# A change to a kernel

A Trainium2 kernel in Tile for eight cores. Each change is traced through the code before it is run; then its result is given, and at the end why.

## The inputs

From the reference program:

~~~python
D_MODEL = 1024
BATCH = 1
SEQ = 512
DEPTH = 2
GRID_W = 64
CTX_LEN = 256
Q_BLOCK = 128
ROPE_THETA = 10000.0
EPS = 1e-6
N_MOD = 6
N_BRANCH = 3
CONV_DIM = 512
CONV_WIDTH = 31
MLA_HEADS = 8
MLA_Q_RANK = 384
MLA_KV_RANK = 256
MLA_NOPE = 64
MLA_ROPE = 32
MLA_V = 64
MLA_QK = MLA_NOPE + MLA_ROPE
GQA_HEADS = 8
GQA_KV_HEADS = 2
GQA_HEAD_DIM = 64
GQA_GROUP = GQA_HEADS // GQA_KV_HEADS
D_FF = 2816
FFN_CONV_WIDTH = 3
MLA_SCALE = MLA_QK ** -0.5
GQA_SCALE = GQA_HEAD_DIM ** -0.5
SECTION_WIDTHS = (2 * CONV_DIM, MLA_Q_RANK, MLA_KV_RANK, MLA_ROPE,
                  GQA_HEADS * GQA_HEAD_DIM, GQA_KV_HEADS * GQA_HEAD_DIM, GQA_KV_HEADS * GQA_HEAD_DIM,
                  N_BRANCH * D_MODEL)
IN_COLS = 2 * CONV_DIM + MLA_Q_RANK + MLA_KV_RANK + MLA_ROPE + (GQA_HEADS + 2 * GQA_KV_HEADS) * GQA_HEAD_DIM + N_BRANCH * D_MODEL
kernel_name = 'hybrid_conv_mla_gqa_dit_trunk'
~~~

The reference program's inputs, by name, type and shape, before any split over the cores:

~~~text
x: bfloat16 [1, 512, 1024]
c: bfloat16 [1, 1024]
ctx: bfloat16 [1, 256, 1024]
c_ctx: bfloat16 [1024]
w_mod: bfloat16 [2, 1024, 6144]
b_mod: bfloat16 [2, 6144]
g_norm1: bfloat16 [2, 1024]
g_norm2: bfloat16 [2, 1024]
w_in: bfloat16 [2, 1024, 5536]
b_gate: bfloat16 [2, 3072]
conv_dw_w: bfloat16 [2, 31, 512]
conv_dw_b: bfloat16 [2, 512]
conv_ln_g: bfloat16 [2, 512]
conv_ln_b: bfloat16 [2, 512]
w_conv_out: bfloat16 [2, 512, 1024]
g_q_a: bfloat16 [2, 384]
w_q_b: bfloat16 [2, 384, 768]
g_kv_a: bfloat16 [2, 256]
w_kv_b: bfloat16 [2, 256, 1024]
g_mla_q: bfloat16 [2, 96]
g_mla_k: bfloat16 [2, 96]
w_mla_o: bfloat16 [2, 512, 1024]
g_gqa_q: bfloat16 [2, 64]
g_gqa_k: bfloat16 [2, 64]
w_gqa_o: bfloat16 [2, 512, 1024]
w_out: bfloat16 [2, 1024, 1024]
w_up: bfloat16 [2, 1024, 5632]
ffn_dw_w: bfloat16 [2, 3, 5632]
ffn_dw_b: bfloat16 [2, 5632]
w_down: bfloat16 [2, 2816, 1024]
~~~

## The kernel

This version passes the check below.

~~~python
import ml_dtypes
import numpy as np
import concourse.bass as bass
from concourse import mybir
AF = mybir.ActivationFunctionType
ALU = mybir.AluOpType
AX = mybir.AxisListType
BF = mybir.dt.bfloat16
F32 = mybir.dt.float32
F16 = mybir.dt.float16
FR = mybir.dt.float32r
EIGHT = ("core_a", "core_b", "hbm")
EPS = 1e-6
FB = (128, 128, 96)
def input_shard_spec():
    last3 = (None, None, EIGHT)
    last2 = (None, EIGHT)
    return {
        "x": last3, "ctx": last3, "w_mod": last3, "b_mod": last2,
        "g_norm1": last2, "g_norm2": last2,
        "conv_dw_w": last3, "conv_dw_b": last2, "conv_ln_g": last2, "conv_ln_b": last2,
        "w_conv_out": last3,
        "w_mla_o": last3, "w_gqa_o": last3, "w_out": last3,
        "w_down": (None, EIGHT, None),
    }
def rope_tables(rot, rows, cols):
    nf = rot // 4
    inv = 1.0 / (10000.0 ** (np.arange(nf, dtype=np.float32) / nf))
    ar, ac = rows[:, None] * inv, cols[:, None] * inv
    ang = np.concatenate([ar, ar, ac, ac], axis=-1)
    return np.cos(ang).T, np.sin(ang).T
def build_consts():
    eye = np.eye(128, dtype=np.float32)
    sel = np.zeros((128, 2), np.float32)
    sel[0:64, 0] = 1.0
    sel[64:128, 1] = 1.0
    rows = np.repeat(np.arange(8), 64).astype(np.float32)
    cols = np.tile(np.arange(64), 8).astype(np.float32)
    own = np.zeros((8, 96, 192), np.float32)
    own[:, :32, 0:32] = 1.0
    own[:, :32, 64:128] = 1.0
    for rot, c0 in ((32, 0), (64, 64)):
        c, s = (a.T for a in rope_tables(rot, rows, cols))
        s = s.reshape(512, 2, 2, rot // 4) * np.array([-1.0, 1.0], np.float32)[None, None, :, None]
        own[:, 32:, c0:c0 + rot] = c.reshape(8, 64, rot)
        own[:, 32:, c0 + rot:c0 + 2 * rot] = s.reshape(8, 64, rot)
    return (np.concatenate([eye, sel], 1).astype(ml_dtypes.bfloat16), eye, own)
class Stream:
    def __init__(self, name, n, nt, cond):
        self.name, self.n, self.nt, self.cond = name, n, nt, cond
        self.nb = n // 128
        self.nh = n // 2
def kernel(tc, ins, outs):
    from contextlib import ExitStack
    with ExitStack() as es:
        K(tc, ins, outs, es).run()
class K:
    def __init__(self, tc, ins, outs, es):
        self.tc, self.nc, self.ins, self.outs = tc, tc.nc, ins, outs
        self.const = es.enter_context(tc.sbuf_pool(name="const", bufs=1))
        self.wp = es.enter_context(tc.sbuf_pool(name="wts", bufs=1))
        self.ex = es.enter_context(tc.sbuf_pool(name="exch", bufs=1))
        self.wk = es.enter_context(tc.sbuf_pool(name="work", bufs=1))
        self.wk2 = es.enter_context(tc.sbuf_pool(name="work2", bufs=2))
        self.wkb = es.enter_context(tc.sbuf_pool(name="workb", bufs=14))
        self.wkf = es.enter_context(tc.sbuf_pool(name="workf", bufs=8))
        self.pb = es.enter_context(tc.psum_pool(name="pbig", bufs=6))
        self.psm = es.enter_context(tc.psum_pool(name="psml", bufs=2))
        self.C = Stream("c", 256, 32, 1)
        self.X = Stream("x", 512, 64, 0)
        self.es = es
        self.nsem = 0
        self.dsts = {}
        self.view = {}
    def big(self, dtype=F32):
        return self.pb.tile([128, 512], F32, name="big")
    def small(self, dtype=F32, cols=512):
        return self.psm.tile([128, cols], dtype, name="sml")
    def dst(self, name, shape, dtype=F16):
        if name not in self.dsts:
            self.dsts[name] = self.ex.tile(shape, dtype, name=name)
        return self.dsts[name]
    def gather(self, out, in_, pat, rearr=False, sizes=None):
        cc = self.cc
        sem = cc.sems[self.nsem]
        self.nsem += 1
        kw = {"rearrange": pat, "sizes": sizes} if rearr else {"repeat": pat}
        inc = cc.remote_dma_broadcast_einops(out, in_, remote_sem=sem, **kw)
        cc.wait_inc(sem, inc, acquire=[out])
    def rsq(self, out, ssq, scale, n, P=128):
        nc = self.nc
        v = self.wk2.tile([128, 32], F32, name="rsqv")
        nc.vector.tensor_scalar(v[0:P, 0:n], ssq, scale, EPS, ALU.mult, ALU.add)
        nc.gpsimd.tensor_tensor(out, v[0:P, 0:n], self.nhalf[0:P, 0:n], ALU.pow)
    def setup(self):
        nc, ins, const = self.nc, self.ins, self.const
        self.pid = nc.sync.partition_id()
        c1n, eyen, ownn = build_consts()
        d1, de, self.do = (nc.inline_tensor(a, name=n) for a, n in ((c1n, "kc1"), (eyen, "kce"), (ownn, "kco")))
        self.c1 = const.tile([128, 130], BF, name="c1")
        nc.sync.dma_start(out=self.c1[:], in_=d1[:, :])
        self.ident = self.c1[:, 0:128]
        self.sel = const.tile([128, 2], F16, name="sel")
        nc.vector.tensor_copy(self.sel[:], self.c1[:, 128:130])
        self.selb = self.c1[:, 128:130]
        self.identh = const.tile([128, 128], F16, name="identh")
        nc.vector.tensor_copy(self.identh[:], self.ident)
        self.identf = const.tile([128, 128], F32, name="identf")
        nc.vector.tensor_copy(self.identf[:], self.ident)
        self.identr = const.tile([128, 128], FR, name="identr")
        nc.vector.tensor_copy(self.identr[:], self.ident)
        self.nhalf = const.tile([128, 32], F32, name="nhalf")
        nc.vector.memset(self.nhalf[:], -0.5)
        self.ones32 = const.tile([128, 1], F32, name="ones32")
        nc.vector.memset(self.ones32[:], 1.0)
        self.ones = const.tile([128, 1], BF, name="ones")
        nc.vector.memset(self.ones[:], 1.0)
        s1 = const.tile([32, 128], BF, name="s1")
        nc.sync.dma_start(out=s1[0:8, :], in_=ins["c"][0, :].rearrange("(k p) -> k p", p=128))
        nc.scalar.dma_start(out=s1[8:16, :], in_=ins["c_ctx"][:].rearrange("(k p) -> k p", p=128))
        nc.scalar.dma_start(out=s1[16:28, :], in_=ins["b_mod"][:, :].rearrange("l (k p) -> (l k) p", p=128))
        nc.scalar.dma_start(out=s1[28:30, :], in_=ins["g_norm1"][:, :])
        nc.scalar.dma_start(out=s1[30:32, :], in_=ins["g_norm2"][:, :])
        xin = self.wk.tile([128, 6, 128], BF, name="xin")
        nc.scalar.dma_start(out=xin[:, 0:2, :], in_=ins["ctx"][0].rearrange("(b p) c -> p b c", p=128))
        nc.scalar.dma_start(out=xin[:, 2:6, :], in_=ins["x"][0].rearrange("(b p) c -> p b c", p=128))
        self.wmod = {}
        self.plg = self.param_loads()
        next(self.plg)
        self.load_wmod(0, lambda: self.some_params(3))
        pt = self.small(BF, 1024)
        nc.tensor.transpose(pt[:, 0:32], s1[:, :], self.ident[0:32, 0:32])
        self.p1 = const.tile([128, 32], F32, name="p1")
        nc.vector.tensor_copy(self.p1[:], pt[:, 0:32])
        th = const.tile([128, 16], F32, name="thc")
        nc.scalar.activation(th[:], self.p1[:, 0:16], AF.Tanh, scale=0.5)
        sc = const.tile([128, 16], F32, name="scf")
        nc.vector.scalar_tensor_tensor(sc[:], th[:], 1.0, self.p1[:, 0:16], ALU.add, ALU.mult)
        self.sc = const.tile([128, 8, 2, 2], BF, name="sc")
        scv = sc[:].rearrange("p (s k) -> p k s", s=2)
        nc.vector.tensor_scalar(scv, scv, 0.5, None, ALU.mult)
        nc.vector.tensor_copy(self.sc[:, :, 0, :], scv)
        nc.vector.tensor_tensor(self.sc[:, :, 1, :], scv, self.sc[:, :, 0, :], ALU.subtract)
        self.xT = {}
        for S, b0 in ((self.C, 0), (self.X, 2)):
            px = self.small(BF, 1024)
            for b in range(S.nb):
                nc.tensor.transpose(px[:, b * 128:b * 128 + 128], xin[:, b0 + b, :], self.ident)
            xt = const.tile([128, S.n], F32, name="xT" + S.name)
            nc.vector.tensor_copy(xt[:], px[:, 0:S.n])
            self.xT[S.name] = xt
    def some_params(self, k):
        for _ in range(k):
            next(self.plg, None)
    def load_wmod(self, l, between=lambda: None):
        nc, ins = self.nc, self.ins
        w = self.wp.tile([128, 8, 768], BF, name="w_mod", tag="modup")
        if l:
            self.hold(w)
        src = ins["w_mod"][l].rearrange("(k p) c -> p k c", p=128)
        for k in range(0, 8, 2):
            nc.sync.dma_start(out=w[:, k:k + 2, :], in_=src[:, k:k + 2, :])
            between()
        self.wmod[l] = w
    def hold(self, tile):
        ap = tile[:]
        while len(ap.shape) > 2:
            ap = ap[:, 0]
        self.nc.gpsimd.memset(ap[0:1, 0:1], 0.0)
    def param_loads(self):
        nc, ins, const, pid = self.nc, self.ins, self.const, self.pid
        ld = nc.sync.dma_start
        self.s2 = s2 = const.tile([80, 128], BF, name="s2")
        nc.gpsimd.memset(s2[:], 0.0)
        self.s3 = s3 = const.tile([32, 128], BF, name="s3")
        nc.gpsimd.memset(s3[:], 0.0)
        self.gr = gr = const.tile([1, 2, 320], BF, name="grow")
        self.own = const.tile([96, 192], F32, name="own")
        yield
        ld(out=self.own[:], in_=self.do[bass.ds(pid, 1), :, :].rearrange("a p c -> (a p) c"))
        for nm, c0, w in (("g_mla_q", 0, 96), ("g_mla_k", 96, 96), ("g_gqa_q", 192, 64), ("g_gqa_k", 256, 64)):
            yield ld(out=gr[:, :, c0:c0 + w], in_=ins[nm][:, :].unsqueeze(0))
        yield ld(out=s2[12:18, :], in_=ins["g_q_a"][:, :].rearrange("l (b c) -> (l b) c", c=128))
        yield ld(out=s2[18:22, :], in_=ins["g_kv_a"][:, :].rearrange("l (b c) -> (l b) c", c=128))
        for l in range(2):
            yield ld(out=s3[16 * l:16 * l + 15, :], in_=ins["conv_dw_w"][l, 0:30, :].rearrange("(p q) c -> p (q c)", q=2))
            yield ld(out=s3[16 * l + 15:16 * l + 16, 0:64], in_=ins["conv_dw_w"][l, 30:31, :])
        for i, nm in enumerate(("conv_dw_b", "conv_ln_g", "conv_ln_b")):
            yield ld(out=s2[6 + 2 * i:8 + 2 * i, 0:64], in_=ins[nm][:, :])
        yield ld(out=s2[0:6, :], in_=ins["b_gate"][:, :].rearrange("l (b c) -> (l b) c", b=3)[:, bass.ds(pid * 128, 128)])
        for i in range(3):
            off = bass.ds(pid * 352 + 128 * i, FB[i])
            yield ld(out=s2[22 + 12 * i:34 + 12 * i, 0:FB[i]], in_=ins["ffn_dw_w"][:, :, :].rearrange("l t (h c) -> (l t h) c", h=2)[:, off])
            yield ld(out=s2[58 + 4 * i:62 + 4 * i, 0:FB[i]], in_=ins["ffn_dw_b"][:, :].rearrange("l (h c) -> (l h) c", h=2)[:, off])
    def setup2(self):
        nc, const = self.nc, self.const
        pt = self.small(BF, 1024)
        nc.tensor.transpose(pt[:, 0:80], self.s2[:, :], self.ident[0:80, 0:80])
        nc.tensor.transpose(pt[:, 80:112], self.s3[:, :], self.ident[0:32, 0:32])
        self.p2 = const.tile([128, 112], F32, name="p2")
        self.p2h = const.tile([128, 112], F32, name="p2h")
        nc.scalar.copy(self.p2[:], pt[:, 0:112])
        nc.scalar.copy(self.p2[64:128, 6:12], pt[0:64, 6:12])
        nc.gpsimd.tensor_scalar(self.p2h[:], self.p2[:], 0.5, None, ALU.mult)
        self.gb = const.tile([96, 2, 320], F32, name="gb")
        on = const.tile([1, 96], BF, name="onerow")
        nc.gpsimd.memset(on[:], 1.0)
        for l in range(2):
            pg = self.small()
            nc.tensor.matmul(pg[0:96, 0:320], on[:], self.gr[:, l, :], start=True, stop=True)
            nc.scalar.copy(self.gb[:, l, :], pg[0:96, 0:320])
    def setup0(self):
        nc, const = self.nc, self.const
        for br, P in (("m", 97), ("g", 65)):
            qk = self.dsts["qk" + br]
            nc.vector.tensor_copy(qk[P - 1:P, 1, :], self.ones32[P - 1:P, :].to_broadcast([1, 768]))
            nc.gpsimd.memset(self.dsts["v" + br][:], 1.0)
        self.y2 = {}
        for S in (self.C, self.X):
            y = const.tile([128, S.n + 32], F16, name="y2" + S.name)
            nc.gpsimd.memset(y[:], 0.0)
            self.y2[S.name] = y
    def P(self, l, nm, i=0, half=False, P=128):
        c = {"bg": 3 * l + i, "dwb": 6 + l, "lng": 8 + l, "lnb": 10 + l, "qa": 12 + 3 * l + i, "kva": 18 + 2 * l + i,
             "fw": 22 + i + 6 * l, "fb": 58 + i + 2 * l}[nm]
        t = self.p2h if half else self.p2
        return t[0:P, c:c + 1]
    def mods(self, l):
        nc = self.nc
        w = self.wmod[l]
        ps = self.small()
        for k in range(8):
            for b in range(6):
                nc.tensor.matmul(ps[:, 4 * b:4 * b + 4], w[:, k, 128 * b:128 * b + 128], self.sc[:, k].rearrange("p a s -> p (a s)"), start=(k == 0 and b == 0), stop=(k == 7 and b == 5))
        pay = self.wk.tile([128, 6, 2], F32, name="modpay")
        bm = self.p1[:, 16 + 6 * l:22 + 6 * l]
        pv = ps[:, 0:24].rearrange("p (b a s) -> p b a s", a=2, s=2)
        nc.vector.tensor_tensor(pay[:], pv[:, :, 0, :], bm.unsqueeze(2).to_broadcast([128, 6, 2]), ALU.add)
        nc.vector.tensor_tensor(pay[:], pv[:, :, 1, :], pay[:], ALU.add)
        allm = self.dst(f"modall{l}", [128, 8, 12], F32)
        self.gather(allm[:], pay[:].rearrange("p b s -> p (b s)"), "R p f -> S p R f")
        if not hasattr(self, "vpid"):
            self.vpid = nc.vector.partition_id()
        m = self.const.tile([128, 6, 2], F32, name=f"mod{l}")
        view = allm[:].rearrange("p r f -> p (r f)").rearrange("p (j r s) -> p j r s", r=8, s=2)
        nc.vector.tensor_copy(m[:].unsqueeze(2), view[:, :, bass.ds(self.vpid, 1), :])
        A = self.const.tile([128, 2, 2], F32, name=f"modA{l}")
        for i, (j, g) in enumerate(((1, 28), (4, 30))):
            nc.vector.tensor_scalar(A[:, i, :], m[:, j, :], 1.0, self.p1[:, g + l:g + l + 1], ALU.add, ALU.mult)
        g1h = self.const.tile([128, 2], F32, name=f"g1h{l}")
        nc.vector.tensor_scalar(g1h[:], m[:, 2, :], 0.5, None, ALU.mult)
        self.mod[l] = m, A, g1h
    def wtile(self, name, shape, hold=True, tag=None):
        t = self.W[name] = self.wp.tile(shape, BF, name=name, tag=tag or name)
        if hold:
            self.hold(t)
        return t
    def win(self, l):
        return self.ins["w_in"][l].rearrange("(k p) c -> p k c", p=128)
    def weights_a(self, l, hold):
        nc, ins = self.nc, self.ins
        lat = self.wtile("w_lat", [128, 8, 1440], hold)
        for k in range(0, 8, 2):
            nc.sync.dma_start(out=lat[:, k:k + 2, :], in_=self.win(l)[:, k:k + 2, 1024:2464])
            if l == 0:
                self.some_params(4)
        if l == 0:
            self.some_params(99)
        wqb = self.wtile("w_qb", [128, 3, 768], hold)
        nc.sync.dma_start(out=wqb[:], in_=ins["w_q_b"][l].rearrange("(k p) c -> p k c", p=128))
        wkvb = self.wtile("w_kvb", [128, 2, 1024], hold)
        nc.sync.dma_start(out=wkvb[:], in_=ins["w_kv_b"][l].rearrange("(k p) c -> p k c", p=128))
    def weights_b(self, l, hold):
        nc, pid = self.nc, self.pid
        glu = self.wtile("w_glu", [128, 8, 128], hold)
        for h in range(2):
            nc.sync.dma_start(out=glu[:, :, 64 * h:64 * h + 64], in_=self.win(l)[:, :, bass.ds(pid * 64 + 512 * h, 64)])
    def weights_c(self, l):
        nc, ins, pid = self.nc, self.ins, self.pid
        g = self.wtile("w_gate", [128, 8, 384])
        for b in range(3):
            nc.sync.dma_start(out=g[:, :, 128 * b:128 * b + 128], in_=self.win(l)[:, :, bass.ds(pid * 128 + 2464 + 1024 * b, 128)])
        wc = self.wtile("w_co", [128, 8, 128])
        for h in range(2):
            nc.sync.dma_start(out=wc[64 * h:64 * h + 64], in_=ins["w_conv_out"][l].rearrange("(k p) c -> p k c", p=64))
        wo = self.wtile("w_o", [128, 8, 128])
        nc.sync.dma_start(out=wo[0:64], in_=ins["w_mla_o"][l].rearrange("(k p) c -> p k c", p=64))
        nc.sync.dma_start(out=wo[64:128], in_=ins["w_gqa_o"][l].rearrange("(k p) c -> p k c", p=64))
        wout = self.wtile("w_out", [128, 8, 128])
        nc.sync.dma_start(out=wout[:], in_=ins["w_out"][l].rearrange("(k p) c -> p k c", p=128))
    def weights_d(self, l):
        nc, ins, pid = self.nc, self.ins, self.pid
        up = self.wtile("w_up", [128, 8, 2, 352], True, "modup")
        src = ins["w_up"][l].rearrange("(k p) c -> p k c", p=128)
        for k in range(0, 8, 4):
            for h in range(2):
                nc.sync.dma_start(out=up[:, k:k + 4, h, :], in_=src[:, k:k + 4, bass.ds(pid * 352 + 2816 * h, 352)])
        dn = self.wtile("w_dn", [128, 3, 1024])
        for i in range(3):
            nc.sync.dma_start(out=dn[0:FB[i], i, :], in_=ins["w_down"][l, 128 * i:128 * i + FB[i], :])
    def diags(self, l):
        diag = self.W["diag"] = self.wp.tile([128, 16, 64], BF, name="diag")
        for q in range(2):
            self.nc.vector.tensor_tensor(
                diag[64 * q:64 * q + 64],
                self.ident[64 * q:64 * q + 64, 64 * q:64 * q + 64].unsqueeze(1).to_broadcast([64, 16, 64]),
                self.p2h[64 * q:64 * q + 64, 80 + 16 * l:96 + 16 * l].unsqueeze(2).to_broadcast([64, 16, 64]), ALU.mult)
    def norm_stats(self, S):
        nc = self.nc
        xt = self.xT[S.name]
        sq = self.wkb.tile([128, 512], BF, name="sq", tag="wb")
        nc.scalar.activation(sq[:, 0:S.n], xt[:], AF.Square)
        ps = self.small()
        for b in range(S.nb):
            nc.tensor.matmul(ps[:, b:b + 1], sq[:, 128 * b:128 * b + 128], self.ones[:], start=True, stop=True)
        pay = self.wk.tile([128, S.nb], F32, name="stpay" + S.name)
        nc.vector.tensor_copy(pay[:], ps[:, 0:S.nb])
        st = self.dst("st" + S.name, [128, 8, S.nb], F32)
        self.gather(st[:], pay[:], "R p f -> S p R f")
    def bcast(self, ps, rb, n, P=128, M=128):
        for b in range(n):
            self.nc.tensor.matmul(ps[0:M, 128 * b:128 * b + 128], rb[:, b:b + 1].to_broadcast([128, M]), self.ident, start=True, stop=True)
    def norm_apply(self, l, S, which):
        nc = self.nc
        xt = self.xT[S.name]
        st = self.dsts["st" + S.name]
        ssq = self.wk2.tile([128, 4], F32, name="ssq")
        nc.vector.tensor_reduce(ssq[:, 0:S.nb], st[:].rearrange("p r b -> p b r"), AX.X, ALU.add)
        r = self.wk2.tile([128, 4], F32, name="rbf")
        self.rsq(r[:, 0:S.nb], ssq[:, 0:S.nb], 1.0 / 1024, S.nb)
        rb = self.wk2.tile([128, 2, 4], BF, name="rbn")
        nc.vector.tensor_copy(rb[:, 0, 0:S.nb], r[:, 0:S.nb])
        nc.vector.tensor_tensor(rb[:, 1, 0:S.nb], r[:, 0:S.nb], rb[:, 0, 0:S.nb], ALU.subtract)
        bc = self.big()
        for b in range(S.nb):
            for i in range(2):
                nc.tensor.matmul(bc[:, 128 * b:128 * b + 128], rb[:, i, b:b + 1].to_broadcast([128, 128]), self.ident, start=(i == 0), stop=(i == 1))
        t = self.wkf.tile([128, 512], F32, name="nt", tag="wf")
        m, A, _ = self.mod[l]
        nc.vector.scalar_tensor_tensor(t[:, 0:S.n], xt[:], A[:, which, S.cond:S.cond + 1], bc[:, 0:S.n], ALU.mult, ALU.mult)
        bias = m[:, 3 * which, S.cond:S.cond + 1]
        if which:
            h = self.wk.tile([128, S.n], F16, name="hown" + S.name)
            nc.scalar.activation(h[:], t[:, 0:S.n], AF.Identity, bias=bias)
            return h[:]
        o = 0 if S.cond else 32
        hv = self.hpay[:, :, :, o:o + S.nt]
        tv = t[:, 0:S.n].rearrange("p (s c) -> p s c", s=8)
        nc.scalar.activation(hv[:, :, 0, :], tv, AF.Identity, bias=bias)
        nc.vector.scalar_tensor_tensor(hv[:, :, 1, :], tv, bias, hv[:, :, 0, :], ALU.add, ALU.subtract)
        return hv[:, :, 0, :]
    def rope_gains(self, l):
        nc = self.nc
        self.tab = {}
        for nm, g0, nope, rot, c0 in (("mq", 0, 64, 32, 0), ("mk", 96, 64, 32, 0), ("gq", 192, 0, 64, 64), ("gk", 256, 0, 64, 64)):
            d = nope + rot
            g = self.gb[:, l, g0:g0 + d]
            C = self.wk.tile([96, d], F32, name="tc" + nm)
            if nope:
                nc.gpsimd.tensor_copy(C[:, 0:nope], g[:, 0:nope])
            nc.gpsimd.tensor_tensor(C[:, nope:d], g[:, nope:d], self.own[:, c0:c0 + rot], ALU.mult)
            Sn = self.wk.tile([96, rot], F32, name="ts" + nm)
            sv = Sn[:].rearrange("p (a h f) -> p a h f", a=2, h=2)
            ov = self.own[:, c0 + rot:c0 + 2 * rot].rearrange("p (a h f) -> p a h f", a=2, h=2)
            gv = g[:, nope:d].rearrange("p (a h f) -> p a h f", a=2, h=2)
            for h in range(2):
                nc.gpsimd.tensor_tensor(sv[:, :, h, :], ov[:, :, h, :], gv[:, :, 1 - h, :], ALU.mult)
            self.tab[nm] = (C, Sn)
    def rope(self, out, src, nm, nh, nope):
        nc = self.nc
        C, Sn = self.tab[nm]
        d = C.shape[1]
        rot = d - nope
        nc.vector.tensor_tensor(out, src, C[:].unsqueeze(1).to_broadcast([96, nh, d]), ALU.mult)
        sw = self.wkf.tile([96, 512], F32, name="sw", tag="wf")
        f = rot // 4
        wv = sw[:, 0:nh * rot].rearrange("p (n a h f) -> p n a h f", n=nh, a=2, h=2)
        sv = Sn[:].rearrange("p (a h f) -> p a h f", a=2, h=2)
        xv = src[:, :, nope:d].rearrange("p n (a h f) -> p n a h f", a=2, h=2)
        for h in range(2):
            nc.vector.tensor_tensor(wv[:, :, :, h, :], xv[:, :, :, 1 - h, :], sv[:, :, h, :].unsqueeze(1).to_broadcast([96, nh, 2, f]), ALU.mult)
        nc.vector.tensor_tensor(out[:, :, nope:d], out[:, :, nope:d], sw[:, 0:nh * rot].rearrange("p (n r) -> p n r", n=nh), ALU.add)
    def qkv(self, l):
        nc, W = self.nc, self.W
        ht = self.dsts["ht"]
        w = W["w_lat"]
        T = 96
        def sec(c0, wd):
            ps = self.big()
            for k in range(8):
                for i in range(2):
                    nc.tensor.matmul(ps[0:T, 0:wd], ht[:, k, i, :], w[:, k, c0:c0 + wd], start=(k == 0 and i == 0), stop=(k == 7 and i == 1))
            return ps
        pqa, pkva = sec(0, 384), sec(384, 288)
        ms = self.wk.tile([T, 32], F32, name="ms")
        rs = self.wk.tile([T, 32], F32, name="rs")
        ep = self.wk.tile([T, 32], F32, name="ep")
        sq = [self.wkf.tile([T, 512], F32, name="sqt", tag="wf") for _ in range(2)]
        def rsqrt(a, b):
            nc.vector.tensor_scalar(ep[:, a:b], ms[:, a:b], EPS, None, ALU.add)
            nc.gpsimd.tensor_tensor(rs[:, a:b], ep[:, a:b], self.nhalf[0:T, a:b], ALU.pow)
        nc.scalar.activation(sq[0][:, 0:384], pqa[0:T, 0:384], AF.Square, scale=384 ** -0.5, accum_out=ms[:, 0:1])
        nc.scalar.activation(sq[1][:, 0:256], pkva[0:T, 0:256], AF.Square, scale=256 ** -0.5, accum_out=ms[:, 1:2])
        nc.scalar.activation(sq[1][:, 256:288], pkva[0:T, 256:288], AF.Square, scale=96 ** -0.5, accum_out=ms[:, 2:3])
        rsqrt(0, 2)
        la = self.wk.tile([T, 640], F32, name="latn")
        nc.scalar.activation(la[:, 0:384], pqa[0:T, 0:384], AF.Identity, scale=rs[:, 0:1])
        nc.vector.tensor_scalar(la[:, 384:640], pkva[0:T, 0:256], rs[:, 1:2], None, ALU.mult)
        kr = self.wk.tile([T, 32], F32, name="krt")
        Ck, Sk = self.tab["mk"]
        nc.vector.tensor_tensor(kr[:], pkva[0:T, 256:288], Ck[:, 64:96], ALU.mult)
        ksw = self.wk.tile([T, 32], F32, name="ksw")
        q4 = lambda ap: ap.rearrange("p (a h f) -> p a h f", a=2, h=2)
        for h in range(2):
            nc.vector.tensor_tensor(q4(ksw[:])[:, :, h, :], q4(pkva[0:T, 256:288])[:, :, 1 - h, :], q4(Sk[:])[:, :, h, :], ALU.mult)
        nc.vector.tensor_tensor(kr[:], kr[:], ksw[:], ALU.add)
        yield "kr"
        pgk, pgq = sec(1184, 256), sec(672, 512)
        vp = self.wk.tile([T, 8, 64], F16, name="vpay", tag="vpay", bufs=2)
        nc.scalar.copy(vp[:].rearrange("p (a g) c -> p a g c", a=2), pgk[0:T, 128:256].rearrange("p (a c) -> p a c", a=2).unsqueeze(2).to_broadcast([T, 2, 4, 64]))
        self.gather(self.dsts["vg"][:, :, 64:128], vp[:], "R (b p) S c -> S (R p) b c", True, dict(p=16))
        pt = self.big()
        for j in range(5):
            nc.tensor.transpose(pt[:, T * j:T * j + T], la[:, 128 * j:128 * j + 128], self.identf[0:T, 0:T])
        l32 = self.wk.tile([128, 5, T], F32, name="l32")
        lh = self.wk.tile([128, 2, 5, T], F16, name="lath")
        for nm, a, e in (("qa", 0, 3), ("kva", 3, 5)):
            gl = self.p2[:, 12 + 3 * l:15 + 3 * l] if nm == "qa" else self.p2[:, 18 + 2 * l:20 + 2 * l]
            nc.vector.tensor_tensor(l32[:, a:e], pt[:, a * T:e * T].rearrange("p (j t) -> p j t", t=T), gl.unsqueeze(2).to_broadcast([128, e - a, T]), ALU.mult)
        nc.scalar.copy(lh[:, 0], l32[:])
        nc.vector.tensor_tensor(lh[:, 1], l32[:], lh[:, 0], ALU.subtract)
        yield "lat"
        wq, wkv = W["w_qb"], W["w_kvb"]
        pq, pk = [], []
        for b in range(2):
            ps = self.big()
            for j in range(3):
                for i in range(2):
                    nc.tensor.matmul(ps[0:T, 0:384], lh[:, i, j, :], wq[:, j, 384 * b:384 * b + 384], start=(j == 0 and i == 0), stop=(j == 2 and i == 1))
            pq.append(ps[0:T, 0:384].rearrange("p (h d) -> p h d", d=96))
        for b in range(2):
            ps = self.big()
            for j in range(2):
                for i in range(2):
                    nc.tensor.matmul(ps[0:T, 0:512], lh[:, i, 3 + j, :], wkv[:, j, 512 * b:512 * b + 512], start=(j == 0 and i == 0), stop=(j == 1 and i == 1))
            pk.append(ps[0:T, 0:512].rearrange("p (h d) -> p h d", d=128))
        yield "up"
        nc.scalar.activation(sq[0][:, 0:512], pgq[0:T, 0:512], AF.Square, scale=0.125)
        nc.vector.tensor_reduce(ms[:, 20:28], sq[0][:, 0:512].rearrange("p (h d) -> p h d", d=64), AX.X, ALU.add)
        nc.scalar.activation(sq[1][:, 0:128], pgk[0:T, 0:128], AF.Square, scale=0.125)
        nc.vector.tensor_reduce(ms[:, 28:30], sq[1][:, 0:128].rearrange("p (h d) -> p h d", d=64), AX.X, ALU.add)
        rsqrt(20, 30)
        tq = self.wkf.tile([T, 8, 64], F32, name="tgq", tag="wf")
        tk = self.wk.tile([T, 2, 64], F32, name="tgk")
        trq = self.wkf.tile([T, 8, 64], FR, name="trgq", tag="wf")
        trk = self.wk.tile([T, 2, 64], FR, name="trgk")
        self.rope(tk[:], pgk[0:T, 0:128].rearrange("p (h d) -> p h d", d=64), "gk", 2, 0)
        nc.vector.tensor_tensor(trk[:], tk[:], rs[:, 28:30].unsqueeze(2).to_broadcast([T, 2, 64]), ALU.mult)
        self.rope(tq[:], pgq[0:T, 0:512].rearrange("p (h d) -> p h d", d=64), "gq", 8, 0)
        nc.vector.tensor_tensor(trq[:], tq[:], rs[:, 20:28].unsqueeze(2).to_broadcast([T, 8, 64]), ALU.mult)
        def tr(src, h, d, ps, c):
            nc.tensor.matmul(ps[0:d, c * T:c * T + T], src[:, h, :], self.identr[0:T, 0:T], start=True, stop=True)
        gp = self.wk.tile([64, 8, 2, T], FR, name="gpay", tag="rsc")
        ps = self.big()
        for h in range(2):
            tr(trk, h, 64, ps, h)
        nc.scalar.copy(gp[:, :, 1, :].rearrange("p (a g) c -> p a g c", a=2), ps[0:64, 0:2 * T].rearrange("p (a c) -> p a c", a=2).unsqueeze(2).to_broadcast([64, 2, 4, T]))
        for b in range(2):
            ps = self.big()
            for h in range(4):
                tr(trq, 4 * b + h, 64, ps, h)
            nc.scalar.copy(gp[:, 4 * b:4 * b + 4, 0, :], ps[0:64, 0:4 * T].rearrange("p (h c) -> p h c", h=4))
        self.gather(self.dsts["qkg"][0:64], gp[:], "R d S s (b p) -> S d s (b R p)", True, dict(p=16))
        yield "gqa"
        for b in range(2):
            s = self.wkf.tile([T, 512], F32, name="sqt", tag="wf")
            s = s[:, 0:384].rearrange("p (h d) -> p h d", d=96)
            nc.scalar.activation(s, pq[b], AF.Square, scale=96 ** -0.5)
            nc.vector.tensor_reduce(ms[:, 4 + 4 * b:8 + 4 * b], s, AX.X, ALU.add)
        for b in range(2):
            s = self.wkf.tile([T, 512], F32, name="sqt", tag="wf")
            s = s[:, 0:256].rearrange("p (h d) -> p h d", d=64)
            nc.scalar.activation(s, pk[b][:, :, 0:64], AF.Square, scale=96 ** -0.5)
            nc.vector.tensor_reduce(ms[:, 12 + 4 * b:16 + 4 * b], s, AX.X, ALU.add)
        nc.vector.tensor_scalar(ms[:, 12:20], ms[:, 12:20], ms[:, 2:3], None, ALU.add)
        rsqrt(4, 20)
        vp = self.wk.tile([T, 8, 64], F16, name="vpay", tag="vpay", bufs=2)
        for b in range(2):
            nc.scalar.copy(vp[:, 4 * b:4 * b + 4, :], pk[b][:, :, 64:128])
        self.gather(self.dsts["vm"][:, :, 0:64], vp[:], "R (b p) S c -> S (R p) b c", True, dict(p=16))
        trm, trm2 = [], []
        for b in range(2):
            t = self.wkf.tile([T, 4, 96], F32, name="tmq", tag="wf")
            self.rope(t[:], pq[b], "mq", 4, 64)
            o = self.wkf.tile([T, 4, 96], FR, name="trmq", tag="wf")
            nc.vector.tensor_tensor(o[:], t[:], rs[:, 4 + 4 * b:8 + 4 * b].unsqueeze(2).to_broadcast([T, 4, 96]), ALU.mult)
            trm.append(o)
        for b in range(2):
            t = self.wkf.tile([T, 4, 64], F32, name="tmk", tag="wf")
            nc.vector.tensor_tensor(t[:], pk[b][:, :, 0:64], Ck[:, 0:64].unsqueeze(1).to_broadcast([T, 4, 64]), ALU.mult)
            o = self.wkf.tile([T, 4, 96], FR, name="trmk", tag="wf")
            r = rs[:, 12 + 4 * b:16 + 4 * b].unsqueeze(2)
            nc.vector.tensor_tensor(o[:, :, 0:64], t[:], r.to_broadcast([T, 4, 64]), ALU.mult)
            nc.vector.tensor_tensor(o[:, :, 64:96], kr[:].unsqueeze(1).to_broadcast([T, 4, 32]), r.to_broadcast([T, 4, 32]), ALU.mult)
            trm2.append(o)
        yield "mla"
        mp = self.wk.tile([96, 8, 2, T], FR, name="mlapay", tag="rsx")
        for i, src in enumerate((trm, trm2)):
            for b in range(2):
                ps = self.big()
                for h in range(4):
                    tr(src[b], h, 96, ps, h)
                nc.scalar.copy(mp[:, 4 * b:4 * b + 4, i, :], ps[0:96, 0:4 * T].rearrange("p (h c) -> p h c", h=4))
        self.gather(self.dsts["qkm"][0:96], mp[:], "R d S s (b p) -> S d s (b R p)", True, dict(p=16))
    def att_max(self, S, br):
        nc = self.nc
        n, nb = S.n, S.nb
        P = 96 if br == "m" else 64
        qk = self.dsts["qk" + br]
        q0 = 0 if S.cond else 256
        mx = self.wk2.tile([128, 4, 2], F32, name="mx")
        parts = ((0, 256),) if S.cond else ((0, 384), (384, 768))
        for b in range(nb):
            for j, (a, e) in enumerate(parts):
                ps = self.big()
                nc.tensor.matmul(ps[:, 0:e - a], qk[0:P, 0, q0 + 128 * b:q0 + 128 * b + 128], qk[0:P, 1, a:e], start=True, stop=True)
                nc.vector.reduce_max(mx[:, b, j:j + 1], ps[:, 0:e - a], axis=AX.X)
        nm = self.wk2.tile([128, 4], BF, name="nm")
        if len(parts) == 2:
            nc.vector.tensor_tensor(mx[:, 0:nb, 0], mx[:, 0:nb, 0], mx[:, 0:nb, 1], ALU.max)
        nc.vector.tensor_scalar(nm[:, 0:nb], mx[:, 0:nb, 0], -1.0, None, ALU.mult)
        pm = self.small()
        for b in range(nb):
            nc.tensor.matmul(pm[P:P + 1, 128 * b:128 * b + 128], nm[:, b:b + 1], self.ident, start=True, stop=True, tile_position=(0, P))
        nc.scalar.copy(qk[P:P + 1, 0, q0:q0 + n], pm[P:P + 1, 0:n])
    def att_main(self, S, br, opay):
        nc = self.nc
        n = S.n
        scale = 96 ** -0.5 if br == "m" else 64 ** -0.5
        qk, va = self.dsts["qk" + br], self.dsts["v" + br]
        q0, nk = (0, 256) if S.cond else (256, 768)
        q = qk[:, 0, q0:q0 + n]
        po = self.big()
        nch = nk // 128
        for b in range(nch):
            ps = self.big()
            nc.tensor.matmul(ps[:, 0:n], qk[:, 1, 128 * b:128 * b + 128], q, start=True, stop=True)
            p = self.wkb.tile([128, 512], BF, name="p", tag="wb")
            nc.scalar.activation(p[:, 0:n], ps[:, 0:n], AF.Exp, scale=scale)
            nc.tensor.matmul(po[:, 0:n], va[:, b, :], p[:, 0:n], start=(b == 0), stop=(b == nch - 1))
        o0, s0 = (0, 64) if br == "m" else (64, 0)
        rc = self.wkf.tile([128, 512], F32, name="rc", tag="wf")
        nc.vector.reciprocal(rc[o0:o0 + 64, 0:n], po[s0:s0 + 64, 0:n])
        perm = lambda ap: ap.rearrange("p (b r t) -> p b r t", r=8, t=16)
        nc.vector.tensor_tensor(opay[o0:o0 + 64, :].rearrange("p (r b t) -> p b r t", r=8, t=16),
                                perm(po[o0:o0 + 64, 0:n]), perm(rc[o0:o0 + 64, 0:n]), ALU.mult)
    def proj(self, ps, w, c0, M, h, n):
        for k in range(8):
            self.nc.tensor.matmul(ps[0:M, 0:n], w[:, k, c0:c0 + M], h[:, k, :], start=(k == 0), stop=(k == 7))
    def conv_glu(self, l, S, h):
        nc, W = self.nc, self.W
        n, nh = S.n, S.nh
        ps = self.big()
        self.proj(ps, W["w_glu"], 0, 128, h, n)
        th = self.wkb.tile([64, 512], F16, name="gth", tag="wb")
        nc.scalar.activation(th[:, 0:n], ps[64:128, 0:n], AF.Tanh, scale=0.5)
        y = self.y2[S.name]
        nc.vector.scalar_tensor_tensor(y[0:64, 15:15 + n], th[:, 0:n], 1.0, ps[0:64, 0:n], ALU.add, ALU.mult)
        nc.vector.tensor_copy(y[64:128, 14:14 + n], y[0:64, 15:15 + n])
    def conv_taps(self, l, S):
        nc, W = self.nc, self.W
        n, nh = S.n, S.nh
        y = self.y2[S.name]
        pc = [self.big(), self.big()]
        for t in range(16):
            for hf in range(2):
                nc.tensor.matmul(pc[hf][64 * hf:64 * hf + 64, 0:nh], W["diag"][:, t, :], y[:, 2 * t + nh * hf:2 * t + nh * hf + nh], start=(t == 0), stop=(t == 15))
        yb = self.wk.tile([128, nh], F16, name="yb" + S.name)
        sq = self.wk2.tile([128, 256], BF, name="ysq")
        for hf in range(2):
            sl = slice(64 * hf, 64 * hf + 64)
            nc.scalar.activation(yb[sl, :], pc[hf][sl, 0:nh], AF.Identity, bias=self.P(l, "dwb")[sl, :])
            nc.scalar.activation(sq[sl, 0:nh], pc[hf][sl, 0:nh], AF.Square, bias=self.P(l, "dwb")[sl, :])
        st = self.small()
        hb = nh // 128
        for i, (t, sel) in enumerate(((yb, self.sel), (sq, self.selb))):
            for b in range(hb):
                c = i * S.nb + 2 * b
                nc.tensor.matmul(st[:, c:c + 2], t[:, 128 * b:128 * b + 128], sel, start=True, stop=True)
        pay = self.wk.tile([128, 2 * S.nb], F32, name="lnpay" + S.name)
        nc.vector.tensor_copy(pay[:], st[:, 0:2 * S.nb])
        sa = self.dst("ln" + S.name, [128, 8, 2 * S.nb], F32)
        self.gather(sa[:], pay[:], "R p f -> S p R f")
        return yb
    def conv_b(self, l, S, yb):
        nc = self.nc
        n, nh, nb = S.n, S.nh, S.nb
        hb = nh // 128
        sa = self.dsts["ln" + S.name]
        s = self.wk2.tile([128, 8], F32, name="lns")
        nc.vector.tensor_reduce(s[:, 0:2 * nb], sa[:].rearrange("p r b -> p b r"), AX.X, ALU.add)
        mu = self.wk2.tile([128, 4], F32, name="lnmu")
        nc.vector.tensor_scalar(mu[:, 0:nb], s[:, 0:nb], -1.0 / 512, None, ALU.mult)
        mq = self.wk2.tile([128, 4], F32, name="lnmq")
        nc.vector.tensor_tensor(mq[:, 0:nb], mu[:, 0:nb], mu[:, 0:nb], ALU.mult)
        va = self.wk2.tile([128, 4], F32, name="lnva")
        nc.vector.scalar_tensor_tensor(va[:, 0:nb], s[:, nb:2 * nb], 1.0 / 512, mq[:, 0:nb], ALU.mult, ALU.subtract)
        nc.vector.tensor_scalar(va[:, 0:nb], va[:, 0:nb], 0.0, None, ALU.max)
        r = self.wk2.tile([128, 4], F32, name="lnr")
        self.rsq(r[:, 0:nb], va[:, 0:nb], 1.0, nb)
        rb = self.wk2.tile([128, 8], F16, name="lnrb")
        nc.vector.tensor_copy(rb[:, 0:nb], r[:, 0:nb])
        nc.vector.tensor_tensor(rb[:, nb:2 * nb], r[:, 0:nb], mu[:, 0:nb], ALU.mult)
        bc = self.big()
        for i in range(2):
            for hf in range(2):
                for b in range(hb):
                    c = i * nb + 2 * b + hf
                    nc.tensor.matmul(bc[64 * hf:64 * hf + 64, i * nh + 128 * b:i * nh + 128 * b + 128], rb[:, c:c + 1].to_broadcast([128, 64]), self.identh, start=True, stop=True)
        t = self.wkf.tile([128, 512], F32, name="lnt", tag="wf")
        nc.vector.tensor_tensor(t[:, 0:nh], yb[:], bc[:, 0:nh], ALU.mult)
        nc.vector.tensor_tensor(t[:, 0:nh], t[:, 0:nh], bc[:, nh:2 * nh], ALU.add)
        v = self.wkf.tile([128, 512], F32, name="lnv", tag="wf")
        nc.vector.tensor_scalar(v[:, 0:nh], t[:, 0:nh], self.P(l, "lng", half=True), self.P(l, "lnb", half=True), ALU.mult, ALU.add)
        th = self.wkf.tile([128, 512], F32, name="lnth", tag="wf")
        nc.scalar.activation(th[:, 0:nh], v[:, 0:nh], AF.Tanh)
        ypay = self.wk.tile([128, nh], F16, name="ypay" + S.name)
        nc.vector.scalar_tensor_tensor(ypay[:], th[:, 0:nh], 1.0, v[:, 0:nh], ALU.add, ALU.mult)
        ya = self.dst("y" + S.name, [128, 8, nh])
        self.gather(ya[:], ypay[:], "R p c -> S p R c")
    def gates(self, l, S, h):
        nc = self.nc
        n = S.n
        T = self.wk.tile([128, 3, n], F16, name="gate" + S.name, tag="gate" + S.name)
        for b in range(3):
            ps = self.big()
            self.proj(ps, self.W["w_gate"], 128 * b, 128, h, n)
            nc.scalar.activation(T[:, b, :], ps[:, 0:n], AF.Tanh, scale=0.5, bias=self.P(l, "bg", b, True))
        return T
    def merge_a(self, l, S, T):
        nc, W = self.nc, self.W
        n, nh = S.n, S.nh
        ya = self.dsts["y" + S.name]
        pc = [self.big(), self.big()]
        for k in range(8):
            for hf in range(2):
                sl = slice(64 * hf, 64 * hf + 64)
                nc.tensor.matmul(pc[hf][:, 0:nh], W["w_co"][sl, k, :], ya[sl, k, :], start=(k == 0), stop=(k == 7))
        u = self.wk.tile([128, n], F16, name="mu0" + S.name)
        for hf in range(2):
            nc.vector.scalar_tensor_tensor(u[:, nh * hf:nh * hf + nh], T[:, 0, nh * hf:nh * hf + nh], 1.0, pc[hf][:, 0:nh], ALU.add, ALU.mult)
        return u
    def merge(self, l, S, T, u0):
        nc, W = self.nc, self.W
        n = S.n
        oa = self.view["o" + S.name]
        u = [u0] + [self.wkb.tile([128, 512], F16, name=f"mu{i}", tag="wb") for i in range(2)]
        po = [self.big(), self.big()]
        for k in range(8):
            for i in range(2):
                sl = slice(64 * i, 64 * i + 64)
                nc.tensor.matmul(po[i][:, 0:n], W["w_o"][sl, k, :], oa[sl, k, :], start=(k == 0), stop=(k == 7))
        for i in range(2):
            nc.vector.scalar_tensor_tensor(u[1 + i][:, 0:n], T[:, 1 + i, :], 1.0, po[i][:, 0:n], ALU.add, ALU.mult)
        nc.vector.tensor_tensor(u[1][:, 0:n], u[1][:, 0:n], u[2][:, 0:n], ALU.add)
        mp = self.wk.tile([128, n], F16, name="mpay" + S.name)
        nc.vector.tensor_tensor(mp[:], u[0][:, 0:n], u[1][:, 0:n], ALU.add)
        self.gather(self.view["m" + S.name], mp[:], "R p c -> S p R c")
    def outproj(self, l, S):
        nc = self.nc
        n = S.n
        ps = self.big()
        self.proj(ps, self.W["w_out"], 0, 128, self.view["m" + S.name], n)
        xt = self.xT[S.name]
        nc.vector.scalar_tensor_tensor(xt[:], ps[:, 0:n], self.mod[l][2][:, S.cond:S.cond + 1], xt[:], ALU.mult, ALU.add)
    def ffn(self, l, S, h):
        nc, W = self.nc, self.W
        n = S.n
        up, dn = W["w_up"], W["w_dn"]
        F = self.wk.tile([128, 3, n], F16, name="F" + S.name, tag="gate" + S.name)
        for i, M in enumerate(FB):
            cs = []
            for hf in range(2):
                half = hf == 1
                ps = self.big()
                for k in range(8):
                    nc.tensor.matmul(ps[0:M, 0:n], up[:, k, hf, 128 * i:128 * i + M], h[:, k, :], start=(k == 0), stop=(k == 7))
                w = [self.P(l, "fw", 12 * i + 2 * t + hf, half, M) for t in range(3)]
                c = self.wkf.tile([128, 512], F32, name=f"cv{hf}", tag="wf")
                nc.scalar.activation(c[0:M, 0:n], ps[0:M, 0:n], AF.Identity, scale=w[1], bias=self.P(l, "fb", 4 * i + hf, half, M))
                nc.vector.scalar_tensor_tensor(c[0:M, 1:n], ps[0:M, 0:n - 1], w[0], c[0:M, 1:n], ALU.mult, ALU.add)
                nc.vector.scalar_tensor_tensor(c[0:M, 0:n - 1], ps[0:M, 1:n], w[2], c[0:M, 0:n - 1], ALU.mult, ALU.add)
                cs.append(c)
            th = self.wkb.tile([128, 512], F16, name="fth", tag="wb")
            nc.scalar.activation(th[0:M, 0:n], cs[1][0:M, 0:n], AF.Tanh)
            nc.vector.scalar_tensor_tensor(cs[1][0:M, 0:n], th[0:M, 0:n], 1.0, cs[1][0:M, 0:n], ALU.add, ALU.mult)
            nc.vector.tensor_tensor(F[0:M, i, :], cs[0][0:M, 0:n], cs[1][0:M, 0:n], ALU.mult)
        rp = self.wk.tile([128, 8, n], F16, name="rspay" + S.name, tag="rs" + S.name)
        for j in range(8):
            ps = self.big()
            for i, M in enumerate(FB):
                nc.tensor.matmul(ps[:, 0:n], dn[0:M, i, 128 * j:128 * j + 128], F[0:M, i, :], start=(i == 0), stop=(i == 2))
            if j % 2:
                nc.vector.tensor_copy(rp[:, j, :], ps[:, 0:n])
            else:
                nc.scalar.copy(rp[:, j, :], ps[:, 0:n])
        self.gather(self.view["rs" + S.name], rp[:], "R p S c -> S p R c", True)
    def ffn_res(self, l, S):
        nc = self.nc
        n = S.n
        ra = self.view["rs" + S.name]
        ps = self.big()
        for k in range(8):
            nc.tensor.matmul(ps[:, 0:n], self.identh[:], ra[:, k, :], start=(k == 0), stop=(k == 7))
        xt = self.xT[S.name]
        nc.vector.scalar_tensor_tensor(xt[:], ps[:, 0:n], self.mod[l][0][:, 5, S.cond:S.cond + 1], xt[:], ALU.mult, ALU.add)
    def declare(self):
        C, X = self.C, self.X
        for l in range(2):
            self.dst(f"modall{l}", [128, 8, 12], F32)
        self.dst("ht", [128, 8, 2, 96])
        self.dst("qkm", [97, 2, 768], FR)
        self.dst("qkg", [65, 2, 768], FR)
        self.dst("vm", [128, 6, 128])
        self.dst("vg", [128, 6, 128])
        self.hpay = self.wk.tile([128, 8, 2, 96], F16, name="hpay")
        self.mod = {}
        for S in (C, X):
            self.dst("st" + S.name, [128, 8, S.nb], F32)
            e1, e2 = (self.dst(f"e{i}" + S.name, [128, 8, S.n]) for i in range(2))
            self.view["h1" + S.name] = self.view["rs" + S.name] = e1[:]
            self.view["o" + S.name] = self.view["h2" + S.name] = e2[:]
            self.view["m" + S.name] = e1[:]
            self.dst("ln" + S.name, [128, 8, 2 * S.nb], F32)
            self.dst("y" + S.name, [128, 8, S.nh])
    def run(self):
        tc, nc = self.tc, self.nc
        self.declare()
        with tc.collective(replica_groups=[list(range(8))], shared_outs=[t[:] for t in self.dsts.values()], sems=47) as cc:
            self.cc = cc
            self.setup()
            for l in range(2):
                self.layer(l)
            X = self.X
            xb = self.wk.tile([128, 512], BF, name="xb")
            nc.vector.tensor_copy(xb[:], self.xT["x"][:])
            pt = self.small(BF, 1024)
            for b in range(4):
                nc.tensor.transpose(pt[:, 128 * b:128 * b + 128], xb[:, 128 * b:128 * b + 128], self.ident)
            op = self.wk.tile([128, 4, 128], BF, name="op")
            nc.vector.tensor_copy(op[:], pt[:, 0:512].rearrange("p (b c) -> p b c", c=128))
            oa = self.dst("oa", [128, 4, 1024], BF)[:] if False else self.view["o" + X.name].bitcast(BF).rearrange("p r c -> p (r c)").rearrange("p (b c) -> p b c", b=4)
            self.gather(oa, op[:], "R p b c -> S p b (R c)")
        nc.sync.dma_start(out=self.outs[0][0].rearrange("(b p) c -> p b c", p=128), in_=oa)
    def layer(self, l):
        C, X = self.C, self.X
        SS = [C, X]
        full = SS if l == 0 else [X]
        for S in SS:
            self.norm_stats(S)
        if l == 0:
            self.W = {}
            self.mods(0)
            self.weights_a(0, False)
            self.weights_b(0, False)
            self.setup0()
        H = {S.name: self.norm_apply(l, S, 0) for S in SS}
        self.gather(self.dsts["ht"][:], self.hpay[:], "R p S i c -> S p R i c", True)
        for S in full:
            self.gather(self.view["h1" + S.name], H[S.name], "R p a c -> S p R (a c)")
        self.weights_c(l)
        if l == 0:
            self.setup2()
        self.rope_gains(l)
        self.diags(l)
        h1 = {S.name: self.view["h1" + S.name] for S in full}
        q = self.qkv(l)
        self.until(q, "lat")
        for S in full:
            self.conv_glu(l, S, h1[S.name])
        self.until(q, "up")
        yb = {}
        for S in full:
            yb[S.name] = self.conv_taps(l, S)
        self.until(q, "gqa")
        T = {}
        T[X.name] = self.gates(l, X, h1[X.name])
        self.until(q, "mla")
        if l == 0:
            T[C.name] = self.gates(l, C, h1[C.name])
        self.until(q, None)
        if l == 0:
            self.load_wmod(1)
        for S in full:
            self.conv_b(l, S, yb[S.name])
        op = {S.name: self.wk.tile([128, S.n], F16, name="opay" + S.name) for S in full}
        u = {}
        self.att_max(X, "g")
        if l == 0:
            self.att_max(C, "g")
        self.att_main(X, "g", op[X.name])
        if l == 0:
            self.att_main(C, "g", op[C.name])
            self.att_max(C, "m")
        self.att_max(X, "m")
        if l == 0:
            self.mods(1)
            self.att_main(C, "m", op[C.name])
            self.gather(self.view["o" + C.name], op[C.name][:], "R p c -> S p R c")
        self.att_main(X, "m", op[X.name])
        self.gather(self.view["o" + X.name], op[X.name][:], "R p c -> S p R c")
        for S in full:
            u[S.name] = self.merge_a(l, S, T[S.name])
        self.weights_d(l)
        for S in full:
            self.merge(l, S, T[S.name], u[S.name])
        for S in full:
            self.outproj(l, S)
            self.norm_stats(S)
        for S in full:
            h = self.norm_apply(l, S, 1)
            self.gather(self.view["h2" + S.name], h, "R p c -> S p R c")
        if l == 0:
            self.weights_a(1, True)
            self.weights_b(1, True)
        for S in full:
            self.ffn(l, S, self.view["h2" + S.name])
        for S in full:
            self.ffn_res(l, S)
    def until(self, gen, mark):
        for m in gen:
            if m == mark:
                break
~~~

## The check

Each version is built for the chip and then run in the instruction-level simulator with its race detector on. The run must end, and the outputs must be finite and agree with the reference within bounds. A version can fail by a data race, a semaphore race, a deadlock, NaN or inf, wrong values, a read of memory that it has not written, or a refusal by the build. The simulator fills memory that was never written with NaN and refuses most reads of bytes that still belong to an earlier tile. Tile gives a tile its slot at its first write; tiles of one tag take their slots in the order in which the code first writes them, while other ready work may be reordered; a deadlock over slots is found when the kernel is built. The race detector takes semaphore waits and drains, with what follows from them, as order. Queue order serves between TensorE's matmuls and transposes, except in the row-tile case below; on another engine it does not order a compute instruction's write after an earlier compute instruction's read, whatever the distance. It also counts as data races, when nothing orders them, two engines on one PSUM bank and 32-partition quadrant, reads included; two matmuls from different row tiles of one tiling mode into one bank and quadrant; and two Pool instructions in which different Q7 cores both read or both write the same 16 partitions, the cores being counted from each operand's start partition. A wait on an engine's compute instruction covers its earlier compute instructions. Most reads of SBUF or PSUM bytes last written under another tensor's name are refused, padding included.

## Change 1, to the kernel above

~~~diff
--- before.py
+++ after.py
@@ -738,6 +738,8 @@
         self.declare()
         with tc.collective(replica_groups=[list(range(8))], shared_outs=[t[:] for t in self.dsts.values()], sems=47) as cc:
             self.cc = cc
+            ms = tc.manual_schedule()
+            ms.__enter__()
             self.setup()
             for l in range(2):
                 self.layer(l)
@@ -751,6 +753,7 @@
             nc.vector.tensor_copy(op[:], pt[:, 0:512].rearrange("p (b c) -> p b c", c=128))
             oa = self.dst("oa", [128, 4, 1024], BF)[:] if False else self.view["o" + X.name].bitcast(BF).rearrange("p r c -> p (r c)").rearrange("p (b c) -> p b c", b=4)
             self.gather(oa, op[:], "R p b c -> S p b (R c)")
+            ms.__exit__(None, None, None)
         nc.sync.dma_start(out=self.outs[0][0].rearrange("(b p) c -> p b c", p=128), in_=oa)
     def layer(self, l):
         C, X = self.C, self.X
~~~

### Trace

1. The diff, hunk by hunk. Hunk 1 enters `tc.manual_schedule()` inside the collective, before `self.setup()`. Hunk 2 exits it after the last `self.gather(oa, ...)`. No shape, index, semaphore count, pool size or tag changes. What is altered is the issue order of everything from setup to the final gather: by its name, code order replaces the scheduler's choice. The context manager's body is not printed.

2. Facts about slots. A tile takes a slot at its first write, and a slot comes free only after every accessor of its previous holder. With reordering, a later reader of an old tile can be brought forward. With code order it cannot. So the question for each tag is: does a new tile's first write stand in the code before the last reader of the holder it must replace?

3. Setup. `self.small()` has 2 slots: `pt` is read by the copy to `p1`, and each `px` is read before the next is taken. `xin` and `s1` are loaded before their readers. `param_loads` is driven by `some_params`; it has ended by `some_params(99)` in `weights_a`, and `setup2`, which reads `s2` and `s3`, comes later. This closes in code order.

4. Tag `modup`, 1 slot. `w_mod` of layer 0 is last read in `mods(0)`; `load_wmod(1)` comes after `until(q, None)`; `mods(1)` reads it before `weights_d` holds `w_up`; `ffn` of layer 0 follows, with no third load before it. Tag `w_lat`: `weights_a(1, True)` comes after layer 0's `qkv` is exhausted. Both close.

5. Tag `big`, 6 slots, layer 0. `norm_apply` takes one `bc` per stream, read by the `scalar_tensor_tensor` immediately after. Entering `qkv`, all six are free.

6. `until(q, "lat")`: `pqa, pkva = sec(0, 384), sec(384, 288)` makes 2 live. Their last readers are the `la` writes and the `ksw` product, before `yield "kr"`. Then `pgk, pgq = sec(1184, 256), sec(672, 512)` and `pt`; `pt` is read by the `l32` products before `yield "lat"`. Left live: `pgk`, `pgq`, so 2.

7. `conv_glu` for C and X: one `ps` each, read by the Tanh and the `scalar_tensor_tensor` in the same call. Still 2 live afterwards.

8. `until(q, "up")`: two `pq` and two `pk` tiles are written, and the generator stops at `yield "up"`. Readers of `pq` and `pk` stand after `yield "gqa"`. Readers of `pgq` stand after `yield "up"`: `nc.scalar.activation(sq[0][:, 0:512], pgq[0:T, 0:512], AF.Square, scale=0.125)` and `self.rope(tq[:], ...)`. `pgk` likewise. Live: 2 + 2 + 2 = 6, the whole pool.

9. Next in the code is `yb[S.name] = self.conv_taps(l, S)` with `pc = [self.big(), self.big()]`, first written by the tap matmuls. Can these get slots in code order? None is free, and the earliest release needs the Square and rope of `pgk` or `pgq`, issued only by the later `self.until(q, "gqa")`.

10. Could the engines still resolve it, as they run independently? TensorE holds the first tap matmul until `pgk` or `pgq` is released. ScalarE's next instructions are `nc.scalar.activation(yb[sl, :], pc[hf][sl, 0:nh], ...)`, which need that matmul. The Squares on `pgq` and `pgk` stand behind them in the same ScalarE queue, and the Trainium skill states that ScalarE's queue is strict FIFO. The cycle is: tap matmul, slot release, Square, yb activation, tap matmul. Code order per engine alone suffices to close it.

11. Why the version before did not stop: the Squares, reductions and ropes of `pgq` and `pgk` need no new `big` tile, so they could be drawn ahead of the taps, after which two slots open. The order of first writes in the tag was still kept.

12. Remaining places. Layer 1 meets the same six tiles before `conv_taps` for X. `gates` after "gqa" finds `pq` and `pk` live, 4, with 2 slots for single `ps` tiles, which fits. `att_main` holds `po` plus one `ps` at a time. The gathers keep their code order and distinct semaphores. Neither hunk creates a new memory access.

13. Weighing. One fault is found, on every path through layer 0: eight `big` tiles are demanded of six slots, with the releases behind the demand. Since a deadlock over slots is found at build, it should be met before any simulation. The remaining uncertainty is whether the unseen context manager really fixes code order. The forecast is a deadlock at the first `conv_taps`.

Verdict before the run: it deadlocks (chance of passing: 6 in 100).

### Result

The version deadlocked.

~~~text
concourse.bass_interp.DeadlockException: Deadlock detected!
Tile big_587 (needed by I-589, InstMatmult from kernel.py::577) is waiting for a slot of tag 'big' (without tag= or offset=, a tile's tag is its name) of pool 'pbig' (bufs=6); all of that tag's slots are held by big_487, big_504, big_563, big_570, big_577, big_582.
If the tiles on a line above must be live at the same time, raise bufs= for their tag or give some of them another tag.
Core 0, ins I-590, InstMatmult from kernel.py::577 deadlocked waiting for instruction I-589, InstMatmult from kernel.py::577 to start in instruction I-590
Core 0, ins I-591, InstMatmult from kernel.py::577 deadlocked waiting for instruction I-590, InstMatmult from kernel.py::577 to start in instruction I-591
Core 0, ins I-594, InstMatmult from kernel.py::577 deadlocked waiting for instruction I-593, InstMatmult from kernels/tile_own_4
~~~

## Trying a fix

Steps 8 to 10 found this. big_487 and big_504 are `pgk` and `pgq`; big_563, big_570, big_577 and big_582 are the `pq` and `pk` pairs; big_587, needed by I-589, is the first `pc` tile. The `pgk` and `pgq` readers must precede the taps in code.

~~~diff
--- before.py
+++ after.py
@@ -782,9 +782,8 @@
         for S in full:
             self.conv_glu(l, S, h1[S.name])
-        self.until(q, "up")
+        self.until(q, "gqa")
         yb = {}
         for S in full:
             yb[S.name] = self.conv_taps(l, S)
-        self.until(q, "gqa")
         T = {}
         T[X.name] = self.gates(l, X, h1[X.name])
~~~

The Squares and ropes now free `pgk` and `pgq` before any further `big` tile is written. The three transpose tiles of the section use those two slots in turn, and each `pc` pair then fits beside four live tiles. The same holds in layer 1, and the `wf` tiles stay within eight. The `ln` gathers now follow the `qkg` gather on every core alike. Fixed order around the collectives, whose code is unseen, is the main remaining risk. Chance of passing: 80 in 100.

The patched version passed the check.

The patched version passed, so the reordering removes the slot cycle in both layers with `manual_schedule` kept around the same code; it was not run on a chip. It cures the fault. It gives up the place of the taps ahead of the GQA section: they and the `ln` gathers now follow the `qkg` gather. The pass does not prove how the unseen context manager orders collectives.

## Why change 1 failed

With code order kept and every slot of the tag held, a first write is sure of a slot where the last reader of some holder stands earlier in the code; otherwise it gets one only if the readers of some holder need not wait for it. The paused generator left no such slot: it stopped with all six slots of `big` live and the holders still to be read, and `conv_taps` then asked for another. On ScalarE the Squares of `pgq` and `pgk` stand behind the `yb` activations, and on VectorE their ropes stand behind the copy to `pay`. Both of these wait for the taps, so order on each engine is enough to close the cycle.

In the passing kernel the scheduler could draw those readers ahead of the taps, since they take no new `big` tile.

On a chip. The build stops while the instructions are being ordered, so no program exists and nothing reaches a chip.

The trace in hindsight. The forecast was right, by the real cause. Steps 6 to 10 decided it: 2 live tiles after "lat", 2 still after `conv_glu`, 6 after "up", then 2 more for the taps.

Step 8 is inexact where it says "`pgk` likewise": the `nc.scalar.copy(vp[:]...)` before `yield "lat"` also reads `pgk`. Its last readers do stand after `yield "up"`, so the count of 6 live tiles holds.

Steps 1 and 13 said that the effect of `tc.manual_schedule()` was inferred, as its body is not printed. The deadlock, and the pass once the readers precede the taps in code, bear out that it keeps code order here, at least on each engine; they do not show whether it also keeps order between engines. Step 12's layer 1 demand was never met alone: the failing build stopped in layer 0, and the patch moves the taps of both layers. The trace named no second fault, and the patched version showed none.

To carry over. When a change makes the scheduler keep code order, walk the code with each tag's live tiles counted against `bufs`, above all where a generator is paused between writing tiles and reading them. If every slot's holder still has a reader later in the code, the first write deadlocks the build where those readers must wait for it, directly or behind another instruction in their engine's order.
